# A change to a kernel

A Trainium2 kernel in Tile. Each change is traced through the code before it is run; then its result is given, and at the end why.

## The inputs

From the reference program:

~~~python
D_MODEL = 1024
BATCH = 1
SEQ = 1024
DEPTH = 1
N_MEM = 256
MIX_WIDTH = D_MODEL
POOL_WIDTH = MIX_WIDTH // 2
POOL_GROUPS = 4
POOL_GROUP_DIM = POOL_WIDTH // POOL_GROUPS
POOL_WINDOWS = (2, 4, 8, 16)
GLA_VALUE_WIDTH = MIX_WIDTH - POOL_WIDTH
GLA_KEY_WIDTH = GLA_VALUE_WIDTH // 2
GLA_HEADS = 4
GLA_DK = GLA_KEY_WIDTH // GLA_HEADS
GLA_DV = GLA_VALUE_WIDTH // GLA_HEADS
GLA_GATE_RANK = 16
GLA_GATE_NORMALIZER = 16.0
GLA_CHUNK = 64
OFF_Q = POOL_WIDTH
OFF_K = OFF_Q + GLA_KEY_WIDTH
OFF_V = OFF_K + GLA_KEY_WIDTH
OFF_G = OFF_V + GLA_VALUE_WIDTH
OFF_R = OFF_G + GLA_GATE_RANK
IN_PROJ_WIDTH = OFF_R + GLA_VALUE_WIDTH
XATTN_HEADS = 4
XATTN_HEAD_DIM = D_MODEL // XATTN_HEADS
D_FF = 2816
CONV_WIDTH = 3
EPS = 1e-6
kernel_name = 'hybrid_pool_gla_memxattn_convffn'
_drawn_inputs = setup_inputs
def setup_inputs(seed: int = 0) -> dict:
    key = jax.random.key(seed)
    ks = jax.random.split(key, 24)
    f32 = jnp.float32
    L = DEPTH
    def nrm(k, shape, scale):
        return jax.random.normal(k, shape, f32) * scale
    def gain(k, shape):
        return 1.0 + 0.05 * jax.random.normal(k, shape, f32)
    return {
        'x': jax.random.normal(ks[0], (BATCH, SEQ, D_MODEL), f32),
        'mem': jax.random.normal(ks[1], (BATCH, N_MEM, D_MODEL), f32),
        'norm_mix_w': gain(ks[2], (L, D_MODEL)),
        'w_in': nrm(ks[3], (L, D_MODEL, IN_PROJ_WIDTH), D_MODEL ** -0.5),
        'pool_w': nrm(ks[4], (L, POOL_GROUPS, POOL_GROUP_DIM, POOL_GROUP_DIM), POOL_GROUP_DIM ** -0.5),
        'pool_scale': 0.5 + 0.05 * jax.random.normal(ks[5], (L, POOL_WIDTH), f32),
        'gk_w2': nrm(ks[6], (L, GLA_GATE_RANK, GLA_KEY_WIDTH), GLA_GATE_RANK ** -0.5),
        'gk_b': nrm(ks[7], (L, GLA_KEY_WIDTH), 0.1),
        'gla_norm_w': gain(ks[8], (L, GLA_DV)),
        'w_out': nrm(ks[9], (L, MIX_WIDTH, D_MODEL), MIX_WIDTH ** -0.5),
        'norm_xattn_w': gain(ks[10], (L, D_MODEL)),
        'norm_mem_w': gain(ks[11], (L, D_MODEL)),
        'xattn_wq': nrm(ks[12], (L, D_MODEL, D_MODEL), D_MODEL ** -0.5),
        'xattn_wkv': nrm(ks[13], (L, D_MODEL, 2 * D_MODEL), D_MODEL ** -0.5),
        'xattn_wo': nrm(ks[14], (L, D_MODEL, D_MODEL), D_MODEL ** -0.5),
        'norm_ffn_w': gain(ks[15], (L, D_MODEL)),
        'ffn_w_up': nrm(ks[16], (L, D_MODEL, 2 * D_FF), D_MODEL ** -0.5),
        'ffn_conv_w': nrm(ks[17], (L, CONV_WIDTH, 2 * D_FF), CONV_WIDTH ** -0.5),
        'ffn_conv_b': nrm(ks[18], (L, 2 * D_FF), 0.01),
        'ffn_w_down': nrm(ks[19], (L, D_FF, D_MODEL), D_FF ** -0.5),
        'norm_final_w': gain(ks[20], (D_MODEL,)),
    }
def setup_inputs(seed=0):
    import zlib
    import numpy as np
    out = dict(_drawn_inputs(seed))
    spreads = {}
    factors = {'gk_b': 3.033,
     'norm_xattn_w': 8.0,
     'norm_mem_w': 7.453,
     'ffn_conv_b': 48.639,
     'norm_ffn_w': 8.0}
    for name, (base, spread) in spreads.items():
        noise = np.random.default_rng([zlib.crc32(name.encode()), seed]).standard_normal(out[name].shape)
        drawn = base * np.exp(spread * noise) if base else spread * noise
        out[name] = __import__('jax').numpy.asarray(drawn.astype(out[name].dtype))
    for name, factor in factors.items():
        out[name] = (out[name] * factor).astype(out[name].dtype)
    return out
~~~

## The kernel

This version passes the check below. Lines that stand in the diff are not repeated here, as marked.

~~~python
from contextlib import ExitStack
import concourse.bass as bass
import concourse.tile as tile
from concourse import mybir
from concourse.masks import make_identity
from concourse._compat import with_exitstack
F32 = mybir.dt.float32
F32R = mybir.dt.float32r
AF = mybir.ActivationFunctionType
ALU = mybir.AluOpType
AX = mybir.AxisListType
PSUM = bass.MemoryType.PSUM
P = 128
T = 1024
D = 1024
KT = D // P
TB = 512
NB = T // TB
M = 256
DFF = 2816
NF = DFF // P
EPS = 1e-6
WINDOWS = (2, 4, 8, 16)
HALO = 16
OFF_Q, OFF_K, OFF_V, OFF_R = 512, 768, 1024, 1552
class Pair:
    def __init__(self, hi, lo):
        self.hi, self.lo = hi, lo
    def __getitem__(self, idx):
        return Pair(self.hi[idx], self.lo[idx])
@with_exitstack
def hybrid_layer(ctx: ExitStack, tc: tile.TileContext, x, mem, norm_mix_w, w_in, pool_w, pool_scale,
                 gk_w2, gk_b, gla_norm_w, w_out, norm_xattn_w, norm_mem_w, wq, wkv, wo,
# ... lines 34 to 41 stand in the diff
    psA = psum.enter_context(tc.tile_pool(name="psA", bufs=5, space=PSUM))
    psB = psum.enter_context(tc.tile_pool(name="psB", bufs=3, space=PSUM))
    uid = [0]
    def nm(s):
        uid[0] += 1
        return f"{s}{uid[0]}"
    def f4(*shape):
        return big.tile([P, *shape], F32, tag="big", name=nm("f"))
    def r4(*shape):
        return big.tile([P, *shape], F32R, tag="big", name=nm("r"))
    def t2(n=528):
        return tmp.tile([P, n], F32, tag="tmp", name=nm("t"))
    def sc(n):
        return small.tile([P, n], F32, tag="small", name=nm("s"))
    def bankA():
        return psA.tile([P, 512], F32, tag="psA", name=nm("pa"))
    def bankB():
        return psB.tile([P, 512], F32, tag="psB", name=nm("pb"))
    def mm3(ps, l, r, start, stop):
        nc.tensor.matmul(ps, l.hi, r.hi, start=start, stop=False)
        nc.tensor.matmul(ps, l.hi, r.lo, start=False, stop=False)
        nc.tensor.matmul(ps, l.lo, r.hi, start=False, stop=stop)
    def split(dst, src, scale=None):
        if scale is None:
            nc.scalar.activation(dst.hi, src, AF.Copy)
            nc.vector.tensor_tensor(dst.lo, src, dst.hi.bitcast(F32), ALU.subtract)
        else:
            nc.scalar.activation(dst.hi, src, AF.Copy, scale=scale)
            nc.vector.scalar_tensor_tensor(dst.lo, src, scale, dst.hi.bitcast(F32), ALU.mult, ALU.subtract)
    def cols(src, c0):
        return src[:, c0:c0 + P].rearrange("(k p) c -> p k c", p=P), KT, P
    def rows(src, k0, nk, c0, n):
        return src[k0 * P:(k0 + nk) * P, c0:c0 + n].rearrange("(k p) c -> p k c", p=P), nk, n
# ... lines 75 to 97 stand in the diff
    plan = []
    def job(specs, gen):
        j = Job(specs, gen)
        ws.specs.extend(specs)
        plan.append(j)
        return j
    def step():
        if not plan or not plan[0].open:
            return None
        j = plan[0]
        if not hasattr(j.gen, "__next__"):
            j.gen = j.gen()
        for cost in j.gen:
            return cost
        j.done = True
        plan.pop(0)
        return 0.0
    def fill(us):
        while us > 0:
            c = step()
            if c is None:
                return
            us -= c
    def finish(j):
        while not j.done:
            plan[0].open = True
            step()
# ... lines 125 to 139 stand in the diff
    class Feat:
        def __init__(self, n, nk=KT):
            self.per = 1024 // n
            self.hi = [r4(self.per, n) for _ in range(nk // self.per)]
            self.lo = [r4(self.per, n) for _ in range(nk // self.per)]
        def k(self, k):
            return Pair(self.hi[k // self.per][:, k % self.per, :], self.lo[k // self.per][:, k % self.per, :])
        def put(self, k0, nk, c0, n, src, scale=None):
            for j in range(0, nk, self.per):
                m = min(self.per, nk)
# ... lines 150 to 176 stand in the diff
        for i in range(len(tiles)):
# ... lines 178 to 188 stand in the diff
    def vg_job(b):
        def gen():
            v = vv[b] = [f4(2, 512), f4(2, 512)]
            g = gl[b] = t2(64).rearrange("p (t c) -> p t c", t=4)
            for half in range(2):
                banks = [bankA() for _ in range(4)]
                yield from proj_tok([ps[:, 0:264] for ps in banks], hmix[b], KT, 4, 264)
                for i, ps in enumerate(banks):
                    vt = v[i // 2][:, i % 2, :]
                    if half == 0:
                        nc.scalar.activation(vt[:, 0:264], ps[:, 0:264], AF.Copy)
                    else:
                        nc.vector.tensor_copy(g[:, i, :], ps[:, 248:264])
                        nc.scalar.activation(vt[:, 264:512], ps[:, 0:248], AF.Copy)
        return job([rows(w_in, kc, 4, OFF_V + half * 264, 264) for half in range(2) for kc in (0, 4)], gen)
    def feat_job(src, c0, nf, h, evac, n=TB):
# ... lines 205 to 211 stand in the diff
        def evac(f, ps):
            if f == 0:
                dst[b] = f4(2, TB)
            nc.scalar.activation(dst[b][:, f, :], ps, AF.Copy)
        return feat_job(w_in, off, 2, lambda: hmix[b], evac)
    def r_job(b):
# ... lines 218 to 224 stand in the diff
        nc.tensor.matmul(ps, poolw[:, g, :], pooled[:, 0:TB], start=True, stop=True)
        split(mixs[b].k(g), ps, pscale(g))
    def pool_job(b):
        def gen():
# ... lines 229 to 235 stand in the diff
                if b + 1 < NB:
                    nc.vector.tensor_copy(phalo[:, g, :], pt[:, TB:])
                s, o = pt, 0
                for j in range(g + 1):
                    d = 1 << j
                    o += d
                    s2 = t2()
                    nc.vector.tensor_tensor(s2[:, o:], s[:, o:], s[:, o - d:TB + HALO - d], ALU.add)
                    s = s2
                pooled = s2 = t2()
                nc.vector.scalar_tensor_tensor(pooled[:, 0:TB], s[:, HALO:], 1.0 / w, pt[:, HALO:], ALU.mult,
                                               ALU.subtract)
                if b == 0:
                    nc.vector.tensor_tensor(pooled[:, 0:w], s[:, HALO:HALO + w], invcnt[:, 0:w], ALU.mult)
                    nc.vector.tensor_tensor(pooled[:, 0:w], pooled[:, 0:w], pt[:, HALO:HALO + w], ALU.subtract)
                if pend:
                    pool_mm(*pend)
                    yield 0.9
                pend = (b, g, pooled)
            yield from spare(5.0)
            pool_mm(*pend)
        return job([cols(w_in, g * P) for g in range(4)], gen)
    def spare(us):
# ... lines 259 to 276 stand in the diff
        if f == 0:
            att["K"] = Feat(M)
        att["K"].put(f, 1, 0, M, ps.unsqueeze(1))
    def vmem_gen():
        V = att["V"] = [Pair(r4(D), r4(D)) for _ in range(2)]
        for half in range(2):
            banks = [bankA() for _ in range(2)]
            yield from proj_tok(banks, att["m"], KT, 2, 512)
# ... lines 285 to 296 stand in the diff
    for b in range(NB):
        J["vg", b] = vg_job(b)
        J["k", b] = kq_job(b, OFF_K, kf)
# ... lines 300 to 324 stand in the diff
    nc.gpsimd.dma_start(out=rows_a[0:88, :], in_=conv_w[0:2, :].rearrange("w (f p) -> (w f) p", p=P))
    nc.gpsimd.dma_start(out=rows_b[0:44, :], in_=conv_w[2, :].rearrange("(f p) -> f p", p=P))
    nc.gpsimd.dma_start(out=rows_b[44:88, :], in_=conv_b.rearrange("(f p) -> f p", p=P))
    nc.gpsimd.dma_start(out=rows_b[88:92, :], in_=pool_scale.rearrange("(f p) -> f p", p=P))
    nc.gpsimd.dma_start(out=rows_b[92:93, :], in_=gla_norm_w.rearrange("(f p) -> f p", p=P))
    gkw = const.tile([17, 256], F32, name="gkw")
    nc.gpsimd.dma_start(out=gkw[0:16, :], in_=gk_w2)
    nc.gpsimd.dma_start(out=gkw[16:17, :], in_=gk_b.rearrange("(o c) -> o c", o=1))
    poolw = const.tile([P, 4, P], F32, name="poolw")
    nc.gpsimd.dma_start(out=poolw, in_=pool_w.rearrange("g c d -> c g d"))
    tm = const.tile([P, 130], F32, name="tm")
    nc.gpsimd.memset(tm, 0.0)
    nc.gpsimd.memset(tm[0:64, 0:64], -0.0625)
    nc.gpsimd.memset(tm[64:128, 64:128], 0.0625)
    nc.gpsimd.memset(tm[0:64, 128:129], 0.0625)
    nc.gpsimd.memset(tm[64:128, 129:130], 0.0625)
    nc.gpsimd.affine_select(out=tm[0:64, 0:64], in_=tm[0:64, 0:64], pattern=[[-1, 64]], compare_op=ALU.is_gt,
                            fill=0.0, base=0, channel_multiplier=1)
    nc.gpsimd.affine_select(out=tm[64:128, 64:128], in_=tm[64:128, 64:128], pattern=[[1, 64]],
                            compare_op=ALU.is_ge, fill=0.0, base=0, channel_multiplier=-1)
    invcnt = const.tile([P, 16], F32, name="invcnt")
    for t in range(16):
# ... lines 347 to 355 stand in the diff
    vec = const.tile([P, 181], F32, name="vec")
    def make_vec():
        ps = bankB()
        nc.tensor.transpose(ps[:, 0:88], rows_a[0:88, :], ident[0:88, 0:88])
        nc.tensor.transpose(ps[:, 88:181], rows_b[0:93, :], ident[0:93, 0:93])
        nc.vector.tensor_copy(vec, ps[:, 0:181])
    def cw(j, f):
        return vec[:, j * 44 + f:j * 44 + f + 1]
    def cb(f):
        return vec[:, 132 + f:133 + f]
    def pscale(g):
        return vec[:, 176 + g:177 + g]
    gnw = vec[:, 180:181]
    def gla(b):
        lg = f4(4, 256)
        ps = bankB()
        for i in range(4):
# ... lines 373 to 378 stand in the diff
                c = 2 * j + i
# ... lines 380 to 387 stand in the diff
        v, k, q = vv[b], kf[b], qf[b]
        pend = None
        for c in range(4):
            first = b == 0 and c == 0
            cs = slice(c * P, (c + 1) * P)
            vc = v[c // 2][:, c % 2, :]
            ps = bankB()
            gm = ps[:, 0:260].rearrange("p (h i) -> p h i", h=2)
            for hp in range(2):
                nc.tensor.matmul(gm[:, hp, :], lg[:, c, hp * P:(hp + 1) * P], tm, start=True, stop=True)
            e1 = t2(260).rearrange("p (h i) -> p h i", h=2)
            nc.scalar.activation(e1, gm, AF.Exp)
            kk = t2(512)
# ... lines 401 to 407 stand in the diff
                                               ALU.mult, ALU.mult)
            nc.vector.tensor_tensor(ks, ks, k[:, :, cs], ALU.mult)
            if not first:
                for hp in range(2):
                    nc.vector.tensor_scalar(state[:, hp, :], state[:, hp, :], e1[:, hp, P:P + 1], None, ALU.mult)
            if pend:
                pend()
            yield 3.0
            ps = bankB()
            for hp in range(2):
                nc.tensor.matmul(ps[:, hp * 256:(hp + 1) * 256], ks[:, hp, :],
                                 qs[:, hp, :, :].rearrange("p h i -> p (h i)"), start=True, stop=True)
            st = t2(512)
            nc.scalar.activation(st, ps, AF.Copy)
            st3 = st.rearrange("p (h i) -> p h i", h=4)
            nc.gpsimd.affine_select(out=st3, in_=st3, pattern=[[0, 4], [1, P]], compare_op=ALU.is_ge, fill=0.0,
                                    base=0, channel_multiplier=-1)
            ps = bankB()
            for hp in range(2):
                nc.tensor.transpose(ps[:, hp * P:(hp + 1) * P], ks[:, hp, :], ident)
            nc.scalar.activation(kt, ps[:, 0:256], AF.Copy)
            yield 2.5
            po = bankB()
            for h in range(4):
                hp, hh = h // 2, h % 2
                o = po[:, h * P:(h + 1) * P]
                nc.tensor.matmul(o, st3[:, h, :], vc[:, h * P:(h + 1) * P], start=True, stop=first)
                if not first:
                    nc.tensor.matmul(o, qs[:, hp, hh, :], state[:, hp, :], start=False, stop=True)
            if not (b == NB - 1 and c == 3):
                ps = bankB()
                kv = ps.rearrange("p (h e) -> p h e", h=2)
                for hp in range(2):
                    nc.tensor.matmul(kv[:, hp, :], kt[:, hp * P:(hp + 1) * P], vc[:, hp * 256:(hp + 1) * 256],
                                     start=True, stop=True)
                for hh in range(2):
                    ps_ = slice(64 * hh, 64 * hh + 64)
                    kvd = kv[ps_, :, hh * P:(hh + 1) * P]
                    if first:
                        nc.vector.tensor_copy(state[ps_, :, :], kvd)
                    else:
                        nc.vector.tensor_tensor(state[ps_, :, :], kvd, state[ps_, :, :], ALU.add)
                for hp in range(2):
                    nc.vector.tensor_scalar(state[:, hp, :], state[:, hp, :], e1[:, hp, P + 1:P + 2], None, ALU.mult)
            on = t2(512)
            on3 = on.rearrange("p (h e) -> p h e", h=4)
            po3 = po.rearrange("p (h e) -> p h e", h=4)
# ... lines 455 to 466 stand in the diff
                ps3 = ps.rearrange("p (h e) -> p h e", h=4)
                m = t2(512).rearrange("p (h e) -> p h e", h=4)
                for j in range(2):
                    nc.vector.scalar_tensor_tensor(m[:, 2 * j:2 * j + 2, :], ps3[:, 2 * j:2 * j + 2, :], gnw,
                                                   rr[b][j][:, :, cs], ALU.mult, ALU.mult)
                mixs[b].put(4, 4, c * P, P, m)
            pend = close
# ... lines 474 to 481 stand in the diff
    finish(J["q", 0])
# ... lines 483 to 489 stand in the diff
    mixs[1] = Feat(TB)
    allow(("r", 1), ("p", 1))
# ... lines 492 to 562 stand in the diff
    def wide():
        return psA.tile([P, T], F32, tag="psA2", name=nm("pw"))
    FP = 2
    gs = [None] * NF
    def conv(ps, f):
        c = f4(T)
        nc.scalar.activation(c, ps, AF.Identity, bias=cb(f), scale=cw(2, f))
        nc.vector.scalar_tensor_tensor(c[:, 1:], ps[:, 0:T - 1], cw(1, f), c[:, 1:], ALU.mult, ALU.add)
        nc.vector.scalar_tensor_tensor(c[:, 2:], ps[:, 0:T - 2], cw(0, f), c[:, 2:], ALU.mult, ALU.add)
# ... lines 572 to 605 stand in the diff
        return job([rows(w_down, part * FP, FP, half * 512, 512) for half in range(2)], gen)
    ups, downs = [], []
    for part in range(NF // FP):
# ... lines 609 to 626 stand in the diff
def kernel(**inputs):
    import numpy as _np
    import concourse.bacc as _bacc
    from concourse.bass_utils import run_bass_kernel_spmd as _run
    nc = _bacc.Bacc("TRN2", target_bir_lowering=False, num_devices=1)
    arrays, args = {}, []
    for name in _INS:
        a = _np.ascontiguousarray(inputs[name])
        if name != "norm_final_w":
            a = a.reshape(a.shape[1:])
        arrays[f"in_{name}_dram"] = a
        args.append(nc.dram_tensor(f"in_{name}_dram", a.shape, mybir.dt.from_np(a.dtype), kind="ExternalInput").ap())
    args.append(nc.dram_tensor("out_0_dram", (T, D), F32, kind="ExternalOutput").ap())
    with tile.TileContext(nc) as tc:
        hybrid_layer(tc, *args)
    r = _run(nc, [arrays], core_ids=[0])
    return r.results[0]["out_0_dram"].reshape(1, T, D)
~~~

## The check

Each version is built for the chip and then run in the instruction-level simulator with its race detector on. The run must end, and the outputs must be finite and agree with the reference within bounds. A version can fail by a data race, a semaphore race, a deadlock, NaN or inf, wrong values, a read of memory that it has not written, or a refusal by the build. The simulator fills memory that was never written with NaN and refuses most reads of bytes that still belong to an earlier tile. Tile gives a tile its slot at its first write; tiles of one tag take their slots in the order in which the code first writes them, while other ready work may be reordered; a deadlock over slots is found when the kernel is built.

## Change 1, to the kernel above

~~~diff
--- before.py
+++ after.py
@@ -34,8 +34,8 @@
                  norm_ffn_w, w_up, conv_w, conv_b, w_down, norm_final_w, out):
     nc = tc.nc
     const = ctx.enter_context(tc.tile_pool(name="const", bufs=1))
-    big = ctx.enter_context(tc.tile_pool(name="big", bufs=36))
-    wts = ctx.enter_context(tc.tile_pool(name="wts", bufs=3))
+    big = ctx.enter_context(tc.tile_pool(name="big", bufs=40))
+    wts = ctx.enter_context(tc.tile_pool(name="wts", bufs=4))
     tmp = ctx.enter_context(tc.tile_pool(name="tmp", bufs=6))
     small = ctx.enter_context(tc.tile_pool(name="small", bufs=8))
     psum = ExitStack()
@@ -75,23 +75,30 @@
     class Stream:
         AHEAD = 2
         def __init__(self):
-            self.specs, self.loaded, self.pos = [], [], 0
+            self.specs, self.units, self.pos, self.raw = [], [], 0, None
         def load(self, upto):
-            while len(self.loaded) < min(upto, len(self.specs)):
-                src, a, b = self.specs[len(self.loaded)]
-                raw = wts.tile([P, a, b], F32, tag="wraw", name=nm("wr"))
-                nc.sync.dma_start(out=raw, in_=src)
-                w = Pair(wts.tile([P, a, b], F32R, tag="whi", name=nm("wh")),
-                         wts.tile([P, a, b], F32R, tag="wlo", name=nm("wl")))
-                nc.scalar.activation(w.hi, raw, AF.Copy)
-                nc.vector.tensor_tensor(w.lo, raw, w.hi.bitcast(F32), ALU.subtract)
-                self.loaded.append(w)
+            while len(self.units) < min(upto, 2 * len(self.specs)):
+                src, a, b = self.specs[len(self.units) // 2]
+                half = len(self.units) % 2
+                if half == 0:
+                    self.raw = wts.tile([P, a, b], F32, tag="wraw", bufs=2, name=nm("wr"))
+                    dma(self.raw, src)
+                raw = self.raw[:, half * (a // 2):(half + 1) * (a // 2), :]
+                w = Pair(wts.tile([P, a // 2, b], F32R, tag="whi", name=nm("wh")),
+                         wts.tile([P, a // 2, b], F32R, tag="wlo", name=nm("wl")))
+                ia = nc.scalar.activation(w.hi, raw, AF.Copy)
+                ib = nc.vector.tensor_tensor(w.lo, raw, w.hi.bitcast(F32), ALU.subtract)
+                if starting:
+                    tc.keep_in_program_order(ia)
+                    tc.keep_in_program_order(ib)
+                self.units.append(w)
         def take(self, ahead=AHEAD):
             self.load(self.pos + 1 + ahead)
-            w, self.loaded[self.pos] = self.loaded[self.pos], None
+            w, self.units[self.pos] = self.units[self.pos], None
             self.pos += 1
             return w
     ws = Stream()
+    starting = [True]
     class Job:
         def __init__(self, specs, gen):
             self.specs, self.gen, self.done, self.open = specs, gen, False, False
@@ -125,15 +132,17 @@
     def weave(chain):
         for us in chain:
             fill(us)
-    def proj_feat(ps, w, h, n=TB):
+    def proj_feat(ps, h, n=TB):
         for k in range(KT):
-            mm3(ps, w[:, k, :], h.k(k), k == 0, k == KT - 1)
+            if k % 4 == 0:
+                w = ws.take()
+            mm3(ps, w[:, k % 4, :], h.k(k), k == 0, k == KT - 1)
             yield n * 3 / 2400
     def proj_tok(banks, feat, nk, step_k, n):
-        for kc in range(0, nk, step_k):
+        for kc in range(0, nk, step_k // 2):
             w = ws.take()
             for i, ps in enumerate(banks):
-                for kk in range(step_k):
+                for kk in range(step_k // 2):
                     a = feat.k(kc + kk)
                     mm3(ps, a[:, i * P:(i + 1) * P], w[:, kk, :], kc + kk == 0, kc + kk == nk - 1)
                     yield n * 3 / 2400
@@ -150,27 +159,44 @@
                 t, o = (k0 + j) // self.per, (k0 + j) % self.per
                 split(Pair(self.hi[t][:, o:o + m, c0:c0 + n], self.lo[t][:, o:o + m, c0:c0 + n]),
                       src[:, j:j + m, :], scale)
+    class Parts:
+        def __init__(self):
+            self.parts = []
+        def k(self, k):
+            return self.parts[k // 2].k(k % 2)
     ident = const.tile([P, P], F32, name="ident")
     make_identity(nc, ident)
     halfneg = const.tile([P, 4], F32, name="halfneg")
     nc.gpsimd.memset(halfneg, -0.5)
-    def bcast_row(src):
+    def dma(dst, src):
+        ins = nc.sync.dma_start(out=dst, in_=src)
+        if starting:
+            tc.keep_in_program_order(ins)
+    def bcast_row(src, q=nc.gpsimd):
         w = f4(D)
-        nc.gpsimd.dma_start(out=w, in_=src.partition_broadcast(P))
+        ins = q.dma_start(out=w, in_=src.partition_broadcast(P))
+        if starting:
+            tc.keep_in_program_order(ins)
         return w
     def load_x(t):
         xt = f4(D)
-        nc.sync.dma_start(out=xt, in_=x[t * P:(t + 1) * P, :])
+        dma(xt, x[t * P:(t + 1) * P, :])
         return xt
     def normed(xt, wb):
         y = f4(D)
         ss = sc(1)
         nc.scalar.activation(y, xt, AF.Square, accum_out=ss)
-        nc.vector.tensor_scalar(ss, ss, 1.0 / D, EPS, ALU.mult, ALU.add)
+        nc.gpsimd.tensor_scalar(ss, ss, 1.0 / D, EPS, ALU.mult, ALU.add)
         rs = sc(1)
         nc.gpsimd.tensor_tensor(rs, ss, halfneg[:, 0:1], ALU.pow)
         nc.vector.scalar_tensor_tensor(y, xt, rs, wb, ALU.mult, ALU.mult)
         return y
+    def put_T(xn, feat, c0):
+        for q in range(2):
+            ps = bankB()
+            for j in range(4):
+                nc.tensor.transpose(ps[:, j * P:(j + 1) * P], xn[:, (4 * q + j) * P:(4 * q + j + 1) * P], ident)
+            feat.put(4 * q, 4, c0, P, ps.rearrange("p (k c) -> p k c", k=4))
     def norm_feat(tiles, wb, feat):
         ahead = normed(tiles[0](), wb)
         yield 3.0
@@ -178,11 +204,7 @@
             xn = ahead
             if i + 1 < len(tiles):
                 ahead = normed(tiles[i + 1](), wb)
-            for q in range(2):
-                ps = bankB()
-                for j in range(4):
-                    nc.tensor.transpose(ps[:, j * P:(j + 1) * P], xn[:, (4 * q + j) * P:(4 * q + j + 1) * P], ident)
-                feat.put(4 * q, 4, i * P, P, ps.rearrange("p (k c) -> p k c", k=4))
+            put_T(xn, feat, i * P)
             yield 2.5
     hmix = [None, None]
     vv, gl, kf, qf, rr, mixs = ([None, None] for _ in range(6))
@@ -205,7 +227,7 @@
         def gen():
             for f in range(nf):
                 ps = bankA()
-                yield from proj_feat(ps[:, 0:n], ws.take(), h(), n)
+                yield from proj_feat(ps[:, 0:n], h(), n)
                 evac(f, ps[:, 0:n])
         return job([cols(src, c0 + f * P) for f in range(nf)], gen)
     def kq_job(b, off, dst):
@@ -218,7 +240,7 @@
         def evac(f, ps):
             if f == 0:
                 rr[b] = [f4(2, TB), f4(2, TB)]
-            nc.scalar.activation(rr[b][f // 2][:, f % 2, :], ps, AF.Silu)
+            nc.scalar.activation(rr[b][f // 2][:, f % 2, :], ps, AF.Copy)
         return feat_job(w_in, OFF_R, 4, lambda: hmix[b], evac)
     def pool_mm(b, g, pooled):
         ps = bankB()
@@ -229,7 +251,7 @@
             pend = None
             for g, w in enumerate(WINDOWS):
                 ps = bankA()
-                yield from proj_feat(ps, ws.take(), hmix[b])
+                yield from proj_feat(ps, hmix[b])
                 pt = t2()
                 nc.vector.tensor_copy(pt[:, 0:HALO], phalo[:, g, :])
                 nc.scalar.activation(pt[:, HALO:], ps, AF.Copy)
@@ -259,18 +281,18 @@
         return
         yield
     xres = [None] * 8
-    def tok_job(src, feat, b, reload=False):
+    def tok_job(src, feat, b, c0, n, reload=False):
+        sk = 1024 // n
         def gen():
+            banks = [bankA() for _ in range(4)]
+            yield from proj_tok([ps[:, 0:n] for ps in banks], feat(), KT, sk, n)
             if reload:
                 for i in range(4):
                     xres[4 * b + i] = load_x(4 * b + i)
-            for half in range(2):
-                banks = [bankA() for _ in range(4)]
-                yield from proj_tok(banks, feat(), KT, 2, 512)
-                for i in range(4):
-                    xr = xres[4 * b + i][:, half * 512:(half + 1) * 512]
-                    nc.vector.tensor_tensor(xr, banks[i], xr, ALU.add)
-        return job([rows(src, kc, 2, half * 512, 512) for half in range(2) for kc in range(0, KT, 2)], gen)
+            for i in range(4):
+                xr = xres[4 * b + i][:, c0:c0 + n]
+                nc.vector.tensor_tensor(xr, banks[i][:, 0:n], xr, ALU.add)
+        return job([rows(src, kc, sk, c0, n) for kc in range(0, KT, sk)], gen)
     mem_t = Pair(None, None)
     att = {}
     def kmem_evac(f, ps):
@@ -285,12 +307,12 @@
             for i in range(2):
                 split(V[i][:, half * 512:(half + 1) * 512], banks[i])
     hx, oo = [None, None], [None, None]
-    def q_job(b, hf):
+    def q_job(b, hd):
         def evac(f, ps):
             if f == 0:
-                att["q", b, hf] = Feat(TB, 4)
-            att["q", b, hf].put(f, 1, 0, TB, ps.unsqueeze(1), 0.0625)
-        return feat_job(wq, hf * 512, 4, lambda: hx[b], evac)
+                att["q", b, hd] = Feat(TB, 2)
+            att["q", b, hd].put(f, 1, 0, TB, ps.unsqueeze(1), 0.0625)
+        return feat_job(wq, hd * 256, 2, lambda: hx[b], evac)
     J = {}
     J["km"] = feat_job(wkv, 0, 8, lambda: att["m"], kmem_evac, M)
     J["vm"] = job([rows(wkv, kc, 2, D + half * 512, 512) for half in range(2) for kc in range(0, KT, 2)], vmem_gen)
@@ -300,25 +322,33 @@
         J["q", b] = kq_job(b, OFF_Q, qf)
         J["r", b] = r_job(b)
         J["p", b] = pool_job(b)
-        J["wout", b] = tok_job(w_out, lambda b=b: mixs[b], b, True)
-    for b in range(NB):
-        for hf in range(2):
-            J["xq", b, hf] = q_job(b, hf)
-    for b in range(NB):
-        J["wo", b] = tok_job(wo, lambda b=b: oo[b], b)
+        for c0 in (0, 512):
+            J["wout", b, c0] = tok_job(w_out, lambda b=b: mixs[b], b, c0, 512, c0 == 0)
+    for hd in range(4):
+        J["xq", 0, hd] = q_job(0, hd)
+    for hd in range(4):
+        J["xq", 1, hd] = q_job(1, hd)
+        J["wo", 0, hd] = tok_job(wo, lambda: oo[0], 0, hd * 256, 256)
+    for c0 in (0, 512):
+        J["wo", 1, c0] = tok_job(wo, lambda: oo[1], 1, c0, 512)
     def allow(*keys):
         for k in keys:
             J[k].open = True
     def load_m(i):
         mt = f4(D)
-        nc.scalar.dma_start(out=mt, in_=mem[i * P:(i + 1) * P, :])
+        dma(mt, mem[i * P:(i + 1) * P, :])
         return mt
-    mts = [load_m(i) for i in range(2)]
-    wb_mem = bcast_row(norm_mem_w)
+    mts = [load_m(0)]
+    wb_mem = bcast_row(norm_mem_w, nc.sync)
+    mts.append(load_m(1))
     att["m"] = Feat(M)
-    weave(norm_feat([lambda i=i: mts[i] for i in range(2)], wb_mem, att["m"]))
+    xn = [normed(mts[i], wb_mem) for i in range(2)]
     ws.load(2)
-    wb_mix = bcast_row(norm_mix_w)
+    put_T(xn[0], att["m"], 0)
+    put_T(xn[1], att["m"], P)
+    xts = [load_x(i) for i in range(2)]
+    wb_mix = bcast_row(norm_mix_w, nc.sync)
+    xts += [load_x(i) for i in range(2, 4)]
     hmix[0] = Feat(TB)
     rows_a = f4(P)
     rows_b = f4(P)
@@ -347,9 +377,8 @@
         nc.gpsimd.memset(invcnt[:, t:t + 1], 1.0 / (t + 1))
     glT = const.tile([17, TB], F32, name="glT")
     nc.gpsimd.memset(glT, 1.0)
-    qbd = [const.tile([P, 2, 2, P], F32, name=f"qbd{i}") for i in range(2)]
-    for i in range(2):
-        nc.gpsimd.memset(qbd[i], 0.0)
+    qbd = const.tile([P, 2, 2, P], F32, name="qbd")
+    nc.gpsimd.memset(qbd, 0.0)
     state = const.tile([P, 2, P], F32, name="state")
     phalo = const.tile([P, 4, HALO], F32, name="phalo")
     nc.gpsimd.memset(phalo, 0.0)
@@ -373,6 +402,7 @@
             nc.tensor.transpose(ps[0:16, i * P:(i + 1) * P], gl[b][:, i, :], ident)
         nc.vector.tensor_copy(glT[0:16, :], ps[0:16, :])
         yield 1.0
+        zs = []
         for j in range(2):
             ps = bankB()
             for i in range(2):
@@ -380,8 +410,12 @@
                 nc.tensor.matmul(ps[:, i * 256:(i + 1) * 256], glT[:, c * P:(c + 1) * P], gkw, start=True, stop=True)
             a = t2(512)
             nc.scalar.activation(a, ps, AF.Abs)
+            zs.append((ps, a))
+        for ps, a in zs:
             nc.scalar.activation(a, a, AF.Exp, scale=-1.0)
+        for ps, a in zs:
             nc.scalar.activation(a, a, AF.Ln, bias=1.0)
+        for j, (ps, a) in enumerate(zs):
             nc.vector.scalar_tensor_tensor(lg[:, 2 * j:2 * j + 2, :].rearrange("p t c -> p (t c)"), ps, 0.0, a,
                                            ALU.min, ALU.subtract)
         yield 5.0
@@ -401,7 +435,7 @@
             ks = kk[:, 0:256].rearrange("p (h i) -> p h i", h=2)
             kt = kk[:, 256:512]
             nc.scalar.activation(ks, gm[:, :, 0:P], AF.Exp, scale=-1.0)
-            qs = qbd[c % 2]
+            qs = qbd
             for hh in range(2):
                 ps_ = slice(64 * hh, 64 * hh + 64)
                 nc.vector.scalar_tensor_tensor(qs[ps_, :, hh, :], q[ps_, :, cs], 0.125, e1[ps_, :, 0:P],
@@ -455,12 +489,15 @@
             nc.scalar.activation(on, po, AF.Square)
             ss = sc(4)
             nc.vector.tensor_reduce(ss, on3, AX.X, ALU.add)
-            nc.vector.tensor_scalar(ss, ss, 1.0 / P, EPS, ALU.mult, ALU.add)
+            nc.gpsimd.tensor_scalar(ss, ss, 1.0 / P, EPS, ALU.mult, ALU.add)
             rs = sc(4)
             nc.gpsimd.tensor_tensor(rs, ss, halfneg, ALU.pow)
             nc.vector.tensor_tensor(on3, po3, rs.unsqueeze(2).broadcast_to([P, 4, P]), ALU.mult)
             def close(on3=on3, c=c, cs=cs):
                 finish(J["r", b])
+                if c == 0:
+                    for t in rr[b]:
+                        nc.scalar.activation(t, t, AF.Silu)
                 ps = bankB()
                 for h in range(4):
                     nc.tensor.transpose(ps[:, h * P:(h + 1) * P], on3[:, h, :], ident)
@@ -474,8 +511,9 @@
             yield 2.0
         yield 2.0
         pend()
+    starting.clear()
     allow("km", "vm")
-    weave(norm_feat([lambda i=i: load_x(i) for i in range(4)], wb_mix, hmix[0]))
+    weave(norm_feat([lambda i=i: xts[i] for i in range(4)], wb_mix, hmix[0]))
     make_vec()
     finish(J["vm"])
     mixs[0] = Feat(TB)
@@ -483,7 +521,7 @@
     allow(("r", 0), ("p", 0))
     weave(gla(0))
     finish(J["p", 0])
-    allow(("wout", 0))
+    allow(("wout", 0, 0), ("wout", 0, 512))
     hmix[1] = Feat(TB)
     weave(norm_feat([lambda i=i: load_x(4 + i) for i in range(4)], wb_mix, hmix[1]))
     finish(J["q", 1])
@@ -492,71 +530,72 @@
     wb_x = bcast_row(norm_xattn_w)
     weave(gla(1))
     finish(J["p", 1])
-    allow(("wout", 1))
+    allow(("wout", 1, 0), ("wout", 1, 512))
     hx[0] = Feat(TB)
     weave(norm_feat([lambda i=i: xres[i] for i in range(4)], wb_x, hx[0]))
-    finish(J["wout", 1])
-    def attend(b, hf):
-        if hf == 0:
-            oo[b] = Feat(TB)
-        o, q, K, V = oo[b], att["q", b, hf], att["K"], att["V"]
-        pT = Feat(TB, 4)
-        prs = {}
-        for i in range(5):
-            if i < 4:
-                ts_ = slice(i * P, (i + 1) * P)
-                ps = bankB()
-                for hh in range(2):
-                    for kk in range(2):
-                        mm3(ps[:, hh * M:(hh + 1) * M], q.k(2 * hh + kk)[:, ts_], K.k(4 * hf + 2 * hh + kk),
-                            kk == 0, kk == 1)
-                ps3 = ps.rearrange("p (h m) -> p h m", h=2)
-                mx = sc(2)
-                nc.vector.tensor_reduce(mx, ps3, AX.X, ALU.max, negate=True)
-                pr = prs[i] = t2(512)
-                sm = sc(2)
-                for hh in range(2):
-                    nc.scalar.activation(pr[:, hh * M:(hh + 1) * M], ps3[:, hh, :], AF.Exp,
-                                         bias=mx[:, hh:hh + 1], accum_out=sm[:, hh:hh + 1])
-                rc = sc(2)
-                nc.vector.reciprocal(rc, sm)
-                for hh in range(2):
-                    nc.vector.tensor_scalar(pr[:, hh * M:(hh + 1) * M], pr[:, hh * M:(hh + 1) * M],
-                                            rc[:, hh:hh + 1], None, ALU.mult)
-            yield 1.8
-            if i > 0:
-                ps = bankB()
-                for j in range(4):
-                    nc.tensor.transpose(ps[:, j * P:(j + 1) * P], prs[i - 1][:, j * P:(j + 1) * P], ident)
-                pT.put(0, 4, (i - 1) * P, P, ps.rearrange("p (j t) -> p j t", j=4))
-        yield 2.0
-        for hh in range(2):
-            for e in range(2):
-                f = 4 * hf + 2 * hh + e
-                ps = bankA()
-                for mc in range(2):
-                    mm3(ps, V[mc][:, f * P:(f + 1) * P], pT.k(2 * hh + mc), mc == 0, mc == 1)
-                o.put(f, 1, 0, TB, ps.unsqueeze(1))
+    def attend(b, hd):
+        q, K, V = att["q", b, hd], att["K"], att["V"]
+        if hd == 0:
+            oo[b] = Parts()
+        pT = Feat(TB, 2)
+        prs = []
+        for i in range(2):
+            ps = bankB()
+            for t in range(2):
+                ts_ = slice((2 * i + t) * P, (2 * i + t + 1) * P)
+                for kk in range(2):
+                    mm3(ps[:, t * M:(t + 1) * M], q.k(kk)[:, ts_], K.k(2 * hd + kk), kk == 0, kk == 1)
+            ps3 = ps.rearrange("p (t m) -> p t m", t=2)
+            mx = sc(2)
+            nc.vector.tensor_reduce(mx, ps3, AX.X, ALU.max, negate=True)
+            pr = t2(512)
+            sm = sc(2)
+            for t in range(2):
+                nc.scalar.activation(pr[:, t * M:(t + 1) * M], ps3[:, t, :], AF.Exp,
+                                     bias=mx[:, t:t + 1], accum_out=sm[:, t:t + 1])
+            rc = sc(2)
+            nc.vector.reciprocal(rc, sm)
+            for t in range(2):
+                nc.vector.tensor_scalar(pr[:, t * M:(t + 1) * M], pr[:, t * M:(t + 1) * M],
+                                        rc[:, t:t + 1], None, ALU.mult)
+            prs.append(pr)
+            yield 1.0 + i
+        for i in range(2):
+            ps = bankB()
+            for mc in range(2):
+                for t in range(2):
+                    nc.tensor.transpose(ps[:, (2 * mc + t) * P:(2 * mc + t + 1) * P],
+                                        prs[i][:, t * M + mc * P:t * M + (mc + 1) * P], ident)
+            pT.put(0, 2, 2 * i * P, 2 * P, ps.rearrange("p (j t) -> p j t", j=2))
+            yield 1.0 + i
+        o = Feat(TB, 2)
+        oo[b].parts.append(o)
+        for e in range(2):
+            f = 2 * hd + e
+            ps = bankA()
+            for mc in range(2):
+                mm3(ps, V[mc][:, f * P:(f + 1) * P], pT.k(mc), mc == 0, mc == 1)
+            o.put(e, 1, 0, TB, ps.unsqueeze(1))
+    finish(J["wout", 1, 512])
+    allow(("xq", 0, 0))
+    hx[1] = Feat(TB)
+    weave(norm_feat([lambda i=i: xres[4 + i] for i in range(4)], wb_x, hx[1]))
     finish(J["xq", 0, 0])
-    allow(("xq", 0, 1))
-    hx[1] = Feat(TB)
-    weave(attend(0, 0))
-    weave(norm_feat([lambda i=i: xres[4 + i] for i in range(4)], wb_x, hx[1]))
-    finish(J["xq", 0, 1])
-    allow(("xq", 1, 0))
-    weave(attend(0, 1))
-    finish(J["xq", 1, 0])
-    allow(("xq", 1, 1))
-    weave(attend(1, 0))
-    finish(J["xq", 1, 1])
-    allow(("wo", 0))
-    weave(attend(1, 1))
-    finish(J["wo", 0])
-    allow(("wo", 1))
+    for hd in range(4):
+        nxt = ("xq", 0, hd + 1) if hd < 3 else ("xq", 1, 0)
+        allow(nxt)
+        weave(attend(0, hd))
+        finish(J[nxt])
+    for hd in range(4):
+        finish(J["xq", 1, hd])
+        allow(("wo", 0, hd))
+        weave(attend(1, hd))
+    finish(J["wo", 0, 3])
+    allow(("wo", 1, 0), ("wo", 1, 512))
     wb_f = bcast_row(norm_ffn_w)
     H3 = [Feat(TB)]
     weave(norm_feat([lambda i=i: xres[i] for i in range(4)], wb_f, H3[0]))
-    finish(J["wo", 1])
+    finish(J["wo", 1, 512])
     psum.close()
     psA = ctx.enter_context(tc.tile_pool(name="psA2", bufs=2, space=PSUM))
     psB = ctx.enter_context(tc.tile_pool(name="psB2", bufs=4, space=PSUM))
@@ -572,34 +611,44 @@
         return c
     def up_job(f):
         def gen():
-            if f == 0:
-                pw = [wide(), wide()]
-                w = [ws.take(), ws.take(0)]
+            pw = [wide(), wide()]
+            c = []
+            for i, off in enumerate((0, NF)):
+                u = [ws.take(0), ws.take()]
                 for b in range(NB):
-                    for i in range(2):
-                        yield from proj_feat(pw[i][:, b * TB:(b + 1) * TB], w[i], H3[b])
-                cg, cv = conv(pw[0], 0), conv(pw[1], NF)
-            else:
-                c = []
-                for off in (0, NF):
-                    w, pw = ws.take(), wide()
-                    for b in range(NB):
-                        yield from proj_feat(pw[:, b * TB:(b + 1) * TB], w, H3[b])
-                    c.append(conv(pw, off + f))
-                cg, cv = c
+                    ps = pw[i][:, b * TB:(b + 1) * TB]
+                    for k in range(KT):
+                        mm3(ps, u[k // 4][:, k % 4, :], H3[b].k(k), k == 0, k == KT - 1)
+                        yield 0.65
+                c.append(conv(pw[i], off + f))
+            cg, cv = c
             nc.scalar.activation(cg, cg, AF.Silu)
             nc.vector.tensor_tensor(cg, cg, cv, ALU.mult)
             gs[f] = Pair(r4(T), r4(T))
             split(gs[f], cg)
         return job([cols(w_up, (off + f) * P) for off in (0, NF)], gen)
+    def down_last(part):
+        def gen():
+            u = [ws.take(0) for _ in range(4)]
+            for t in range(8):
+                for half in range(2):
+                    ps = bankB()
+                    for i in range(FP):
+                        mm3(ps, gs[part * FP + i][:, t * P:(t + 1) * P], u[2 * half + i][:, 0, :],
+                            i == 0, i == FP - 1)
+                        yield 0.65
+                    xr = xres[t][:, half * 512:(half + 1) * 512]
+                    nc.vector.tensor_tensor(xr, ps, xr, ALU.add)
+                nc.sync.dma_start(out=out[t * P:(t + 1) * P, :], in_=normed(xres[t], wb_n))
+        return job([rows(w_down, part * FP, FP, half * 512, 512) for half in range(2)], gen)
     def down_job(part):
         def gen():
             for half in range(2):
-                w = ws.take()
+                u = [ws.take(0), ws.take()]
                 for t in range(8):
                     ps = bankB()
                     for i in range(FP):
-                        mm3(ps, gs[part * FP + i][:, t * P:(t + 1) * P], w[:, i, :], i == 0, i == FP - 1)
+                        mm3(ps, gs[part * FP + i][:, t * P:(t + 1) * P], u[i][:, 0, :], i == 0, i == FP - 1)
                         yield 0.65
                     xr = xres[t][:, half * 512:(half + 1) * 512]
                     nc.vector.tensor_tensor(xr, ps, xr, ALU.add)
@@ -609,18 +658,16 @@
         ups += [up_job(part * FP + i) for i in range(FP)]
         if part > 0:
             downs.append(down_job(part - 1))
-    downs.append(down_job(NF // FP - 1))
+    downs.append(down_last(NF // FP - 1))
     ws.load(ws.pos + 2)
     H3.append(Feat(TB))
     ups[0].open = True
     n3 = norm_feat([lambda i=i: xres[4 + i] for i in range(4)], wb_f, H3[1])
     for us in n3:
         fill(min(us, 2.0))
+    wb_n = bcast_row(norm_final_w)
     for j in list(plan):
         finish(j)
-    wb_n = bcast_row(norm_final_w)
-    for t in range(8):
-        nc.sync.dma_start(out=out[t * P:(t + 1) * P, :], in_=normed(xres[t], wb_n))
 _INS = ["x", "mem", "norm_mix_w", "w_in", "pool_w", "pool_scale", "gk_w2", "gk_b", "gla_norm_w", "w_out",
         "norm_xattn_w", "norm_mem_w", "xattn_wq", "xattn_wkv", "xattn_wo", "norm_ffn_w", "ffn_w_up",
         "ffn_conv_w", "ffn_conv_b", "ffn_w_down", "norm_final_w"]
~~~

### Trace

1. The diff, hunk by hunk.
 - Pools: big 36 to 40, wts 3 to 4.
 - Stream: each spec becomes two units, with tag wraw at 2 slots and half-size whi/wlo; `starting` pins order.
 - proj_feat and proj_tok take units themselves.
 - Parts, dma, bcast_row on sync, `ss` on gpsimd, put_T.
 - r_job copies, with Silu moved into close.
 - tok_job works per column block; q_job works per head; the job order is new.
 - The prologue is reordered; qbd becomes one tile.
 - gla keeps two `a` tiles and two psB banks.
 - attend works per head.
 - up_job has a new loop order; down_last and down_job use units; the final norm moves into down_last.

2. SBUF space per partition, in bytes.
 - big: 40 × 4096 = 163840.
 - wraw: 2 × 4224 = 8448 (4 × 264 × 4 each). whi and wlo: 8 × 2112 = 16896.
 - tmp: 6 × 2112 = 12672. small: 8 × 32 = 256.
 - const: ident 512, halfneg 32, gkw 1024, poolw 2048, tm 544, invcnt 64, glT 2048, qbd 2048, state 1024, phalo 256, vec 736, in all 10336.
 - The sum is 212448. The Trainium skill's SBUF page gives about 208 KiB usable, which is 212992. It fits, by about 400 bytes.

3. Do the units match what the consumers index? `cols` gives [P,8,128], so a unit is [P,4,128] and `w[:, k % 4, :]` with a take at k = 0 and 4 matches. In vg, a 4-row spec gives 2-row units and `step_k // 2` = 2. In vm and wout, 2-row specs give 1-row units. In wo block 0, n = 256 gives sk = 4 and units of 2. In w_down a unit is one row, read as `u[i][:, 0, :]`. All agree.

4. Can the unit slots lock? A take at position p loads up to p+2. That needs the slot of p-2, whose matmuls are already in the code. In up_job, `take(0), take()` holds p and p+1 and loads p+2 and p+3, reusing slots up to p-1, which are consumed. down_last holds four units in four slots and nothing follows. wraw has two slots, and both halves of a raw tile are read before the second next raw. No cycle.

5. `nc.gpsimd.tensor_scalar(ss, ...)` works on SBUF, so the ban on PSUM for that engine is not touched. Its successor `pow` reads the same partitions on the same cores. In close, `finish(J["r", b])` comes before the Silu over both rr tiles, only at c == 0, and the products come after it. With the single qbd, the off-diagonal zeros are never overwritten, and the next chunk's writes follow the previous chunk's matmuls as ordinary dependencies.

6. Two `a` tiles and two psB banks in gla: the third psB bank stays for pool_mm. Across a yield the pool job keeps only `pooled` of tmp, so the six slots suffice.

7. Attention indices. For hd, q.k(0..1) meets K.k(2hd), K.k(2hd+1). ps holds two token tiles of 256 columns. Transposes place block (mc, t) at (2mc+t)·128, and the view with j = 2 hands mc as the row and 256 tokens to `pT.put(0, 2, 2 * i * P, 2 * P, ...)`. For i = 1 the columns are 256:512. `Parts.k` at k = 7 gives parts[3].k(1), written by attend(0, 3). Plan order matches the calls: xq(0,·), then xq(1,hd) and wo(0,hd) alternating, each xq(1,hd) finished before attend(1,hd). Correct.

8. Does big lock at attend(0,2)? K 4, V 4, xres 8, hx[0] 8, hx[1] 8 make 32. The first two output parts add 4, q(2) 2 and pT 2, so 40. The scores free q(2), and q(3) takes those two. `o` then waits, but the e = 1 matmuls need only a psA bank and free pT, and the f = 1 matmuls of xq(0,3) free hx[0]. It moves on.

9. up_job for f = 0 runs while H3[1] is being made: `ups[0].open = True`, then `for us in n3: fill(min(us, 2.0))`. Does every `H3[1]` read come after its writes in code order? The new loop goes `for i ...: for b in range(NB): ... for k`, with `yield 0.65` after each mm3. So eight steps on b = 0 for pw[0] come first, then b = 1 for pw[0].

10. The fills by hand. fill(2.0) subtracts 0.65 until nothing is left: 1.35, 0.70, 0.05, -0.60, so four steps per call.
 - Yield 1 (3.0, before any put_T): k = 0..3 of H3[0].
 - put_T for tile 0 writes columns 0:128 of H3[1]; the fill does k = 4..7 of H3[0].
 - put_T for tile 1 writes columns 128:256; the fill does b = 1, k = 0..3.
 The operand is `H3[b].k(k)`, all 512 columns of hi and lo. Columns 256:512 have been written by no instruction yet.
 - put_T for tile 2 writes 256:384; the fill does b = 1, k = 4..7, with 384:512 still missing.
 - put_T for tile 3 comes only after that.

11. Is there anything that postpones these reads? `step` checks only `plan[0].open`, and `finish(J["wo", 1, 512])` leaves ups[0] at the front. Dependencies follow code order, so a write coded later is held behind the read, not ahead of it. The old order ran both i on b = 0 first: 16 steps of 0.64, four per fill, precisely the four fills before put_T of tile 3. The new order halves that to eight steps. The fault is in the program itself, on every schedule.

12. What do the reads hit? H3[1] is a fresh Feat of eight big tiles. Their slots have served other tiles, and columns 256:512 have not been written under the new name.

13. The remaining places. wide() takes two slots of two banks, with psB2's four making eight. down_last reads wb_n, assigned before the final `finish` loop, and norms xres[t] after both halves are added. Both hold.

14. Weighing: space, weight slots, attention indices and big pressure close. The b = 1 matmuls of up_job 0 come before half of H3[1] is written, for certain. The forecast is a read of memory that this tile has not written or that still holds an earlier tile's bytes.

Verdict before the run: it reads memory that it has not written, or goes out of bounds (chance of passing: 4 in 100).

### Result

The version read memory that it had not written, or went out of bounds.

~~~text
RuntimeError: Attempt to read data for sbuf tensor r1130_5911 (id: 884) accessed memory that's potentially conflicting with
  - r846_4258 (line 51, id: 672)
~~~

## Trying a fix

Steps 9 to 11 found it: up_job(0) reads all 512 columns of H3[1] before the later put_T calls. The message fits: tile r1130_5911, id 884, is read while bytes still belong to r846_4258, id 672, made at line 51. The repair puts sixteen b = 0 steps first.

~~~diff
--- before.py
+++ after.py
@@ -614,12 +614,22 @@
             pw = [wide(), wide()]
             c = []
-            for i, off in enumerate((0, NF)):
-                u = [ws.take(0), ws.take()]
+            if f == 0:
+                u = [ws.take(0) for _ in range(4)]
                 for b in range(NB):
-                    ps = pw[i][:, b * TB:(b + 1) * TB]
-                    for k in range(KT):
-                        mm3(ps, u[k // 4][:, k % 4, :], H3[b].k(k), k == 0, k == KT - 1)
-                        yield 0.65
-                c.append(conv(pw[i], off + f))
+                    for i in range(2):
+                        ps = pw[i][:, b * TB:(b + 1) * TB]
+                        for k in range(KT):
+                            mm3(ps, u[2 * i + k // 4][:, k % 4, :], H3[b].k(k), k == 0, k == KT - 1)
+                            yield 0.65
+                c = [conv(pw[0], 0), conv(pw[1], NF)]
+            else:
+                for i, off in enumerate((0, NF)):
+                    u = [ws.take(0), ws.take()]
+                    for b in range(NB):
+                        ps = pw[i][:, b * TB:(b + 1) * TB]
+                        for k in range(KT):
+                            mm3(ps, u[k // 4][:, k % 4, :], H3[b].k(k), k == 0, k == KT - 1)
+                            yield 0.65
+                    c.append(conv(pw[i], off + f))
             cg, cv = c
             nc.scalar.activation(cg, cg, AF.Silu)
~~~

The four fills before the last put_T run four steps each, precisely the sixteen b = 0 steps, so b = 1 starts after H3[1] is complete. The first job now holds four units in four slots; take(0) loads none beyond them, so no slot wait closes a cycle. No steps are spare in that count. A second fault in the final norm or down_last could still have been hidden, but none is visible. Chance of passing: 88 in 100.

The patched version passed the check.

The pass confirms that the sixteen b = 0 steps before the last `put_T` close the read; the patched version was not run on a chip. The patch cures the fault. Job 0 alone gives up the change's order: its first `conv` is coded after all of its matmuls, and it no longer loads the first two units of job 1. Its own four units are still loaded at its start. Opening `ups[0]` only after `n3` ends would also do, at the price of that weave.

## Why change 1 failed

The rule comes from the code and the message: a read coded before its write is ordered ahead of it, so each read of `H3[1]` must be coded after the last `put_T`. The passing kernel's f = 0 order protected these reads, by putting both weight columns on b = 0 first, together with the cap in `fill(min(us, 2.0))`: uncapped, the first yield of 3.0 would run five steps, and the seventeenth step would read `H3[1]` before the last `put_T`. A chip would be harmed: the matmul would multiply stale bytes (not run).

The trace in hindsight. The forecast was right, and for the real cause. Step 10 decided it by counting four steps per fill against eight steps on b = 0; step 11 rightly closed the thought that something might postpone the reads. The recounts hold: 212448 bytes against about 208 KiB, and 40 big slots at `attend(0, 2)`. The failing run already settled that the build accepted the space and met no slot deadlock, so the doubts in steps 2, 4 and 8 close. The pass of the patched version shows no second fault behind the first.

To carry over. When a change reorders the loops of a generator woven by `fill` into the code that produces its operand, or alters the costs that it yields or the amounts given to `fill`, count the steps per fill and check that the first read of each block comes after the last write of it in code order.
